# A change to a kernel

A Trainium2 kernel in Tile. Each change is traced through the code before it is run; then its result is given, and at the end why.

## The inputs

From the reference program:

~~~python
D_MODEL = 1024
BATCH = 1
SEQ = 256
DEPTH = 4
N_MIXERS = 3
Q_BLK = 128
EPS = 1e-6
NEG = -1e30
FORCE = 1e4
NSA_HEADS = 16
NSA_DK = 64
NSA_KV = 4
NSA_REP = NSA_HEADS // NSA_KV
CMP_LEN = 32
CMP_STRIDE = 16
CMP_HID = 256
SEL_LEN = 64
SEL_TOPK = 16
WIN = 512
NSA_QW = NSA_HEADS * NSA_DK
NSA_KVW = NSA_KV * NSA_DK
NSA_IN = NSA_QW + 6 * NSA_KVW + 3 * NSA_HEADS
SB_HEADS = 16
SB_DH = D_MODEL // SB_HEADS
DIFF_HEADS = 8
DIFF_DH = D_MODEL // (2 * DIFF_HEADS)
D_FF = 2816
N_A = (DEPTH + 2) // 3
N_B = (DEPTH + 1) // 3
N_C = DEPTH // 3
kernel_name = "hybrid_nsa_stickbreak_diffattn_macaron"
_drawn_inputs = setup_inputs
def setup_inputs(seed: int = 0) -> dict:
    key = jax.random.key(seed)
    ks = jax.random.split(key, 18)
    def nrm(k, shape, s):
        return s * jax.random.normal(k, shape, jnp.float32)
    return {
        'x': nrm(ks[0], (BATCH, SEQ, D_MODEL), 1.0),
        'c': nrm(ks[1], (BATCH, D_MODEL), 1.0),
        'ada_w': nrm(ks[2], (DEPTH, D_MODEL, 9 * D_MODEL), 0.5 * D_MODEL ** -0.5),
        'ada_b': nrm(ks[3], (DEPTH, 9 * D_MODEL), 0.02),
        'norm_g': 1.0 + nrm(ks[4], (DEPTH, 6, D_MODEL), 0.05),
        'ffn_w1': nrm(ks[5], (DEPTH, 2, D_MODEL, 2 * D_FF), D_MODEL ** -0.5),
        'ffn_w2': nrm(ks[6], (DEPTH, 2, D_FF, D_MODEL), D_FF ** -0.5),
        'nsa_w_in': nrm(ks[7], (N_A, D_MODEL, NSA_IN), D_MODEL ** -0.5),
        'nsa_cmp_pe': nrm(ks[8], (N_A, 2, CMP_LEN, NSA_DK), 0.1),
        'nsa_cmp_w1': nrm(ks[9], (N_A, 2, CMP_LEN * NSA_DK, CMP_HID), (CMP_LEN * NSA_DK) ** -0.5),
        'nsa_cmp_w2': nrm(ks[10], (N_A, 2, CMP_HID, NSA_DK), CMP_HID ** -0.5),
        'nsa_w_out': nrm(ks[11], (N_A, NSA_QW, D_MODEL), NSA_QW ** -0.5),
        'sb_w_in': nrm(ks[12], (N_B, D_MODEL, 3 * D_MODEL), D_MODEL ** -0.5),
        'sb_w_out': nrm(ks[13], (N_B, D_MODEL, D_MODEL), D_MODEL ** -0.5),
        'diff_w_in': nrm(ks[14], (N_C, D_MODEL, 3 * D_MODEL), D_MODEL ** -0.5),
        'diff_lam': nrm(ks[15], (N_C, 4, DIFF_DH), 0.1),
        'diff_subln_g': 1.0 + nrm(ks[16], (N_C, 2 * DIFF_DH), 0.05),
        'diff_w_out': nrm(ks[17], (N_C, D_MODEL, D_MODEL), D_MODEL ** -0.5),
    }
def setup_inputs(seed=0):
    import zlib
    import numpy as np
    out = dict(_drawn_inputs(seed))
    spreads = {}
    factors = {}
    for name, (base, spread) in spreads.items():
        noise = np.random.default_rng([zlib.crc32(name.encode()), seed]).standard_normal(out[name].shape)
        drawn = base * np.exp(spread * noise) if base else spread * noise
        out[name] = jnp.asarray(drawn.astype(out[name].dtype))
    for name, factor in factors.items():
        out[name] = (out[name] * factor).astype(out[name].dtype)
    return out
~~~

## The kernel

This version passes the check below. Parts that the changes do not touch are left out, as marked.

~~~python
import math
from contextlib import ExitStack
import concourse.bass as bass
import concourse.tile as tile
from concourse import mybir
from concourse._compat import with_exitstack
from concourse.masks import make_identity
import concourse._compat as _compat
def _warn_once_fixed(msg, *args, **kwargs):
    kwargs.pop("level", None)
    pass
_compat.warn_once_per_call_stack = _warn_once_fixed
_compat.log.warn_once_per_call_stack = _warn_once_fixed
try:
    import concourse.bass as _b
    _b.log.warn_once_per_call_stack = _warn_once_fixed
except Exception:
    pass
FT = mybir.dt.float32
FR = mybir.dt.float32r
BF = mybir.dt.bfloat16
AF = mybir.ActivationFunctionType
OP = mybir.AluOpType
AX = mybir.AxisListType
D = 1024
T = 256
DEPTH = 4
DFF = 2816
EPS = 1e-6
BIG = 1e30
KC = D // 128
NCMP = 15
ROOT_D = 32.0
@with_exitstack
def trunk_kernel(ctx, tc, x, c, ada_w, ada_b, norm_g, ffn_w1, ffn_w2, nsa_w_in, nsa_cmp_pe, nsa_cmp_w1,
# ... lines 36 to 38 left out
    def dap(t, off, ap):
        return bass.AP(tensor=t.tensor, offset=t.offset + off, ap=ap)
    consts = ctx.enter_context(tc.tile_pool(name="consts", bufs=1))
    stream = ctx.enter_context(tc.tile_pool(name="stream", bufs=1))
    work = ctx.enter_context(tc.tile_pool(name="work", bufs=1))
    psum = ctx.enter_context(tc.tile_pool(name="psum", bufs=1, space=bass.MemoryType.PSUM))
    NRAW, NSPLIT, NS2, NBIG = 7, 9, 6, 4
    HELD, HEAD, FIRST, NHB = 3, 2, 3, 6
    RATE = (0.8, 1.0, 0.5)
    AHEAD = 2
    NACC = 5
    ADA_GAP = 4
    def bank(tag, shape, name):
        n = {"acc": 4, "mm": 2, "tp": 2}[tag]
        return psum.tile(shape, FT, name=name, tag=tag, bufs=n)
    def s2(shape, name, dt=FT):
        return work.tile(shape, dt, name=name, tag="s2", bufs=NS2)
    def big(shape, name, dt=FT):
        return work.tile(shape, dt, name=name, tag="big", bufs=NBIG)
    def small(shape, name, bufs=4):
        return work.tile(shape, FT, name=name, tag=name, bufs=bufs)
    slopes = [2.0 ** (-8.0 * (h + 1) / 16) for h in range(16)]
    dslopes = slopes[1::2]
    c8 = consts.tile([8, 128], FT, name="c8")
    nc.sync.dma_start(out=c8, in_=c.rearrange("b (k p) -> (b k) p", p=128))
    cT = consts.tile([128, KC], FT, name="cT")
    ident = consts.tile([128, 128], FT, name="ident")
# ... lines 66 to 69 left out
    ones_col = consts.tile([128, 1], FT, name="ones_col")
    nc.vector.memset(ones_col, 1.0)
    mhalf = consts.tile([128, 4], FT, name="mhalf")
    nc.vector.memset(mhalf, -0.5)
    ones = consts.tile([128, 128], FT, name="ones")
# ... lines 75 to 77 left out
    gT = consts.tile([128, DEPTH * 6 * KC], FT, name="gT")
    abT = consts.tile([128, DEPTH * 72], FT, name="abT")
# ... lines 80 to 86 left out
    def turn_gains():
        while gains:
            ld, o = gains.pop()
            pt = bank("acc", [128, 96], "pt_g")
            nc.tensor.transpose(pt, ld, ident[:96, :96])
            nc.scalar.copy(o, pt)
    xs = [consts.tile([128, D], FT, name=f"x{h}") for h in range(2)]
    after_silu.close()
    yh = consts.tile([128, KC, T], FR, name="yh")
    yl = consts.tile([128, KC, T], FR, name="yl")
    junk = consts.tile([128, 512], BF, name="junk")
    def raw_load(ap, shape, name):
        t = stream.tile([128] + shape, FT, name="raw_" + name, tag="raw", bufs=NRAW)
        aps = ap if isinstance(ap, list) else [(slice(0, 128), ap)]
        for sl, a in aps:
            nc.sync.dma_start(out=t[sl], in_=a)
        return t
    gate_on = []
    def hi_lo(hi, lo, src):
        with ExitStack() as st:
            for ins in gate_on:
                st.enter_context(tc.issue_after(ins))
            nc.scalar.copy(hi, src)
            nc.vector.tensor_sub(lo, src, hi)
    def split_q(ap, name):
        r = raw_load(ap, [2, 512], name)
        hi = stream.tile([128, 2, 512], FR, name="hi_" + name, tag="hi", bufs=NSPLIT)
        lo = stream.tile([128, 2, 512], FR, name="lo_" + name, tag="lo", bufs=NSPLIT)
        for j in range(2):
            a, b = (t[:, j].rearrange("p (r g c) -> p g r c", r=4, g=2) for t in (hi, lo))
            hi_lo(a, b, r[:, j].rearrange("p (g r c) -> p g r c", r=4, g=2))
        ada_pump()
        return [(hi[:, j], lo[:, j]) for j in range(2)]
    def split(ap, shape, name):
        r = raw_load(ap, shape, name)
        hi = stream.tile([128] + shape, FR, name="hi_" + name, tag="hi", bufs=NSPLIT)
        lo = stream.tile([128] + shape, FR, name="lo_" + name, tag="lo", bufs=NSPLIT)
        hi_lo(hi, lo, r)
        ada_pump()
        return hi, lo
    def rows(w, off, ld, k0, nk, ncol):
        return dap(w, off + k0 * 128 * ld, [[ld, 128], [128 * ld, nk], [1, ncol]])
    def split_cols(w, off, ld, ncol, name):
        nk = max(1, min(8, 1024 // ncol))
        res = []
        for k0 in range(0, KC, nk):
            p = split(rows(w, off, ld, k0, nk, ncol), [nk, ncol], name)
            res += [(p[0][:, j], p[1][:, j]) for j in range(nk)]
        return res
    AB, G = {}, {}
    def ada_pieces(i, s, cbs, finish):
        accs = []
        def piece(cb, k0):
            if k0 == 0:
                a = work.tile([128, 512], FT, name="ada_acc", tag="ada_acc", bufs=NACC)
# ... lines 142 to 156 left out
    def row_sums(accs, name):
        p = bank("tp", [128, 512], name)
        for j, a in enumerate(accs):
            nc.tensor.matmul(p[32 * j:32 * j + 32, :], ones[:, 0:32], a, start=True, stop=True)
        return p
    def col_finish(i, s, accs):
        held = []
        def sums():
            p = row_sums(accs, "p_ada")
            rs = s2([128, 512], "ada_r")
            nc.scalar.copy(rs, p)
            c16 = work.tile([16, 128], FT, name="ada_c", tag="ada_c", bufs=1)
            for j in range(4):
                nc.scalar.dma_start(out=c16[4 * j:4 * j + 4, :],
                                    in_=rs[32 * j:32 * j + 1, :].rearrange("a (q c) -> a q c", q=4))
            held.append(c16)
        def columns():
            ab = AB[i, s] = work.tile([128, 2 * KC], FT, name="ab", tag="ab", bufs=3)
            p = bank("tp", [128, 16], "p_adaT")
            nc.tensor.transpose(p, held[0], ident[:16, :16])
            r0, g0 = i * 72 + s * 24, (i * 6 + 2 * s) * 8
            nc.vector.tensor_add(ab[:, 8:16], p[:, 0:8], abT[:, r0:r0 + 8])
            nc.vector.scalar_tensor_tensor(ab[:, 0:8], p[:, 8:16], 1.0, abT[:, r0 + 8:r0 + 16], op0=OP.add, op1=OP.add)
            nc.vector.tensor_mul(ab[:, 0:8], ab[:, 0:8], gT[:, g0:g0 + 8])
        def later():
            sums()
            q = ada["queue"]
            q += [(None, lambda: None)] * (ADA_GAP - len(q))
            q.insert(ADA_GAP, ((i, s, 0), columns))
        return [later]
    def first_columns(cbs):
        if not AB:
            AB[0, 0] = work.tile([128, 2 * KC], FT, name="ab", tag="ab", bufs=3)
        ab = AB[0, 0]
        for cb, a in cbs:
            p = bank("acc" if cb % 2 == 0 else "tp", [128, 4], "p_ada0")
            for j in range(4):
                nc.tensor.matmul(p[:, j:j + 1], a[:, j * 128:(j + 1) * 128], ones_col, start=True, stop=True)
            if cb < 2:
                nc.vector.tensor_add(ab[:, 8 + cb * 4:12 + cb * 4], p, abT[:, cb * 4:cb * 4 + 4])
            else:
                o = ab[:, cb * 4 - 8:cb * 4 - 4]
                nc.vector.scalar_tensor_tensor(o, p, 1.0, abT[:, cb * 4:cb * 4 + 4], op0=OP.add, op1=OP.add)
# ... lines 200 to 202 left out
    def first_sums(cb):
        a = work.tile([128, 512], FT, name="ada_acc", tag="ada_acc", bufs=NACC)
        for k0 in range(0, KC, 2):
            r = raw_load(dap(ada_w, k0 * 128 * 9 * D + cb * 512, [[9 * D, 128], [128 * 9 * D, 2], [1, 512]]),
                         [2, 512], "ada")
            for j in range(2):
                k = k0 + j
                with ExitStack() as st:
                    for ins in summed[-1:]:
                        st.enter_context(tc.issue_after(ins))
                    if k == 0:
                        ins = nc.vector.tensor_scalar(a, r[:, j], cT[:, k:k + 1], None, op0=OP.mult)
                    else:
                        ins = nc.vector.scalar_tensor_tensor(a, r[:, j], cT[:, k:k + 1], a, op0=OP.mult, op1=OP.add)
                summed.append(ins.ins)
        return a
    def gate_finish(i, s, accs):
        def sums():
            g = G[i, s] = work.tile([128, D], FT, name="g", tag="g", bufs=1)
            for n in range(2):
                tc.keep_in_program_order(nc.scalar.dma_start(
                    out=g[:, n * 512:(n + 1) * 512],
                    in_=dap(norm_g, (i * 6 + 2 * s + 1) * D + n * 512, [[0, 128], [1, 512]])))
            for n in range(2):
                p = bank("tp", [128, 512], "p_gate")
                nc.tensor.matmul(p, ones, accs[n], start=True, stop=True)
                o = g[:, n * 512:(n + 1) * 512]
                nc.vector.scalar_tensor_tensor(o, p, ROOT_D * (1.0 if s == 1 else 0.5), o, op0=OP.mult, op1=OP.mult)
        return [sums]
    ada = {"queue": [], "rate": 0.0, "credit": 0.0}
    def ada_add(i, s, cbs):
        ada["queue"] += [((i, s, cbs[0]), f) for f in ada_pieces(i, s, cbs, col_finish if cbs[0] == 0 else gate_finish)]
    aside = set()
    def ada_pump():
        ada["credit"] += ada["rate"]
        n = len(nc.cur_bb.bb.instructions)
        while ada["credit"] >= 1 and ada["queue"]:
            ada["credit"] -= 1
            ada["queue"].pop(0)[1]()
        aside.update(i.name for i in nc.cur_bb.bb.instructions[n:])
    pinned = []
    def pin(f, *args):
        n = len(nc.cur_bb.bb.instructions)
        with ExitStack() as st:
            for ins in pinned:
                st.enter_context(tc.issue_after(ins))
            f(*args)
        pe = [i for i in nc.cur_bb.bb.instructions[n:] if i.engine == mybir.EngineType.PE and i.name not in aside]
        if pe:
            pinned[:] = pe[-1:]
    def ada_flush(i, s, cbs):
        while any(key == (i, s, cbs[0]) for key, _ in ada["queue"]):
            ada["queue"].pop(0)[1]()
    def rstd(ss, name):
        r = small([128, 1], name)
        nc.vector.tensor_scalar(r, ss[:, 0:1], ss[:, 1:2], D * EPS, op0=OP.add, op1=OP.add)
        nc.gpsimd.tensor_tensor(r, r, mhalf[:, 0:1], op=OP.pow)
        return r
    def norm_in(h):
        xt = xs[h]
        ss = small([128, 2], "ssx")
        for n in range(2):
            sq = nc.scalar.activation(junk, xt[:, n * 512:(n + 1) * 512], AF.Square, accum_out=ss[:, n:n + 1])
        return rstd(ss, "rx"), sq
    def turn(xn, n, tag="tp"):
        p = bank(tag, [128, 4, 128], "p_y")
        for j in range(4):
            k = 4 * n + j
            nc.tensor.transpose(p[:, j, :], xn[:, k * 128:(k + 1) * 128], ident)
        return p
    def modulate(ab, p, h, n, vec=False):
        tok = slice(h * 128, (h + 1) * 128)
        y = s2([128, 4, 128], "y")
        for j in range(4):
            k = 4 * n + j
            if vec:
                nc.vector.tensor_scalar(y[:, j, :], p[:, j, :], ab[:, k:k + 1], ab[:, 8 + k:9 + k], op0=OP.mult, op1=OP.add)
            else:
                nc.scalar.activation(y[:, j, :], p[:, j, :], AF.Identity, scale=ab[:, k:k + 1], bias=ab[:, 8 + k:9 + k])
        nc.vector.tensor_copy(yh[:, 4 * n:4 * n + 4, tok], y)
        nc.vector.tensor_sub(yl[:, 4 * n:4 * n + 4, tok], y, yh[:, 4 * n:4 * n + 4, tok])
    def scaled(xn, h, n, r):
        return nc.vector.tensor_scalar(xn[:, n * 512:(n + 1) * 512], xs[h][:, n * 512:(n + 1) * 512], r, ROOT_D,
                                       op0=OP.mult, op1=OP.mult)
    def pre(i, s, h):
        r, sq = norm_in(h)
        xn = big([128, D], "xn")
        for n in range(2):
            xni = scaled(xn, h, n, r)
            modulate(AB[i, s], turn(xn, n), h, n)
        return sq.ins, xni.ins
    def post(i, s, h, f, final=False):
        xt, g = xs[h], G[i, s]
        ss = small([128, 2], "ssf")
        u = big([128, D], "u")
        for n in range(2):
            nc.scalar.activation(junk, f[n], AF.Square, accum_out=ss[:, n:n + 1])
            if n:
                r = rstd(ss, "rf")
            nc.vector.tensor_mul(u[:, n * 512:(n + 1) * 512], f[n], g[:, n * 512:(n + 1) * 512])
        for n in range(2):
            sl = slice(n * 512, (n + 1) * 512)
            nc.vector.scalar_tensor_tensor(xt[:, sl], u[:, sl], r, xt[:, sl], op0=OP.mult, op1=OP.add)
            if final:
                (nc.scalar if n else nc.sync).dma_start(out=out[0, h * 128:(h + 1) * 128, sl], in_=xt[:, sl])
    def mm_w(o, w, cols, ks=range(KC), first=True, last=True):
        for k in ks:
            wh, wl = w[k]
            nc.tensor.matmul(o, cols(wh), yh[:, k, :], start=first and k == 0, stop=False)
            nc.tensor.matmul(o, cols(wh), yl[:, k, :], start=False, stop=False)
            nc.tensor.matmul(o, cols(wl), yh[:, k, :], start=False, stop=last and k == KC - 1)
    def mm_x(o, w, h, cols):
        tok = slice(h * 128, (h + 1) * 128)
        n = len(w)
        for k in range(n):
            wh, wl = w[k]
            nc.tensor.matmul(o, yh[:, k, tok], cols(wh), start=k == 0, stop=False)
            nc.tensor.matmul(o, yh[:, k, tok], cols(wl), start=False, stop=False)
            nc.tensor.matmul(o, yl[:, k, tok], cols(wh), start=False, stop=k == n - 1)
    def mm_acc(acc, lh, ll, w, first, last, ns=(0, 1)):
        wh, wl = w
        for n in ns:
            sl = slice(n * 512, (n + 1) * 512)
            nc.tensor.matmul(acc[n], lh, wh[:, sl], start=first, stop=False)
            nc.tensor.matmul(acc[n], lh, wl[:, sl], start=False, stop=False)
        for n in ns:
            sl = slice(n * 512, (n + 1) * 512)
            nc.tensor.matmul(acc[n], ll, wh[:, sl], start=False, stop=last)
    class Ffn:
        NB = DFF // 256
        def __init__(self, i, a):
            self.off1 = (i * 2 + a) * D * 2 * DFF
            self.off2 = (i * 2 + a) * DFF * D
            self.w1, self.w2, self.accs, self.begun = {}, {}, {}, HEAD
        def up(self, b, gate=None, part=1):
            w = self.w1.setdefault(b, [[], []])
            for k0 in range(len(w[0]), 4 * part + 4, 4):
                for j in range(2):
                    hi, lo = split(rows(ffn_w1, self.off1 + j * DFF + b * 256, 2 * DFF, k0, 4, 256), [4, 256], "w1")
                    w[j] += [(hi[:, k], lo[:, k]) for k in range(4)]
                if gate is not None:
                    gate_on[:] = gate
            gate_on[:] = []
            return w
        def down(self, b):
            if b not in self.w2:
                self.w2[b] = [split(dap(ffn_w2, self.off2 + (2 * b + j) * 128 * D, [[D, 128], [1, D]]), [D], "w2")
                              for j in range(2)]
            return self.w2[b]
        def h_of(self, b):
            return self.hb[:, b % NHB, 0], self.hb[:, b % NHB, 1]
        def gx(self, p, b, h, ks):
            tok = slice(h * 128, (h + 1) * 128)
            wg, wu = self.w1[b]
            for k in ks:
                st, sp = k == 0, k == KC - 1
                nc.tensor.matmul(p[:, 0], yh[:, k, tok], wg[k][0], start=st, stop=False)
                nc.tensor.matmul(p[:, 0], yh[:, k, tok], wg[k][1], start=False, stop=False)
                nc.tensor.matmul(p[:, 1], yh[:, k, tok], wu[k][0], start=False, stop=False)
                nc.tensor.matmul(p[:, 1], yh[:, k, tok], wu[k][1], start=False, stop=False)
                nc.tensor.matmul(p[:, 0], yl[:, k, tok], wg[k][0], start=False, stop=False)
                nc.tensor.matmul(p[:, 1], yl[:, k, tok], wu[k][0], start=False, stop=sp)
        def hx(self, p, b, h):
            tok = slice(h * 128, (h + 1) * 128)
            sg = s2([128, 256], "sg")
            nc.scalar.activation(sg, p[:, 0], AF.Silu)
            nc.vector.tensor_mul(sg, sg, p[:, 1])
            pt = bank("tp", [128, 2, 128], "p_hx")
            for cc in range(2):
                nc.tensor.transpose(pt[:, cc, :], sg[:, cc * 128:(cc + 1) * 128], ident)
            hh, hl = self.h_of(b)
            nc.scalar.copy(hh[:, :, tok], pt)
            nc.vector.tensor_sub(hl[:, :, tok], pt, hh[:, :, tok])
        def new_hb(self):
            self.hb = work.tile([128, NHB, 2, 2, T], FR, name="hb", tag="qkv", bufs=1)
        def head(self, h, gate):
            if h == 0:
                self.new_hb()
            for b in range(HEAD):
                if b and h == 0:
                    yield
                if b:
                    gate_on[:] = gate
                self.up(b, gate)
                p = bank("mm", [128, 2, 256], "p_gx")
                self.gx(p, b, h, range(KC))
                self.hx(p, b, h)
            yield
        def first(self):
# ... lines 392 to 403 left out
            def products(b, n):
                for cc in range(2):
                    if not n:
                        ps.append(bank("mm" if b == 0 else "acc", [128, 2, T], "p_gu"))
                    self.gu(ps[2 * b + cc], b, cc, range(KC // 2 * n, KC // 2 * (n + 1)))
                    if n:
                        self.hu(ps[2 * b + cc], b, cc)
            for n in range(2):
                done = summed[-1]
                gate = first_columns([(cb, cbs[cb]) for cb in (n, n + 2)])
                pt = [turn(xn[h], n) for h in range(2)]
                for h in range(2):
                    modulate(AB[0, 0], pt[h], h, n, h == 1)
                gate_on[:] = [gate] if n else [done]
                if n:
                    products(FIRST - 1, 0)
                    for b in range(FIRST):
                        self.up(b)
                        products(b, 1)
                else:
                    for b in range(FIRST - 1):
                        self.up(b, part=0)
# ... lines 426 to 429 left out
                    cbs[3] = first_sums(3)
                    gate_on[:] = [gate]
                    self.up(FIRST - 1, part=0)
            self.begun = FIRST
            return gate
        def f2(self, b, h, ns=(0, 1)):
            if h not in self.accs:
                self.accs[h] = [bank("acc", [128, 512], f"f{h}{n}") for n in range(2)]
            w2, (hh, hl) = self.down(b), self.h_of(b)
            tok = slice(h * 128, (h + 1) * 128)
            for cc in range(2):
                mm_acc(self.accs[h], hh[:, cc, tok], hl[:, cc, tok], w2[cc], b == 0 and cc == 0,
                       b == self.NB - 1 and cc == 1, ns)
        def gu(self, p, b, cc, ks):
            for j, w in enumerate(self.w1[b]):
                mm_w(p[:, j, :], w, lambda t: t[:, cc * 128:(cc + 1) * 128], ks, j == 0, j == 1)
        def hu(self, p, b, cc):
            hh, hl = self.h_of(b)
            sg = s2([128, T], "sg")
            nc.scalar.activation(sg, p[:, 0, :], AF.Silu)
            nc.vector.tensor_mul(sg, sg, p[:, 1, :])
            nc.scalar.copy(hh[:, cc, :], sg)
            nc.vector.tensor_sub(hl[:, cc, :], sg, hh[:, cc, :])
        def f1(self, b, cc):
            self.up(b)
            self.down(b)
            p = bank("mm", [128, 2, T], "p_gu")
            self.gu(p, b, cc, range(KC))
            self.hu(p, b, cc)
        def body(self):
# ... lines 460 to 462 left out
            for b in range(self.begun, self.NB + 1):
                if b < self.NB:
                    self.f1(b, 0)
                for ns in ((0, 1),) if b < self.NB else ((0,), (1,)):
                    self.f2(b - 1, 0, ns)
                if b - 1 < self.NB - HELD:
# ... lines 469 to 471 left out
        def tail(self):
            for n in range(2):
                for b in range(self.NB - HELD, self.NB):
                    self.f2(b, 1, (n,))
    HALVES = [(0, 0), (0, 1), (1, 0), (1, 1)]
    class Mixer:
        def __init__(self, i, lj):
            self.i, self.lj, self.accs, self.w, self.wo = i, lj, {}, {}, {}
        def out_proj(self, part, h, pairs=(0, 1), ns=(0, 1)):
            tok = slice(h * 128, (h + 1) * 128)
            if h not in self.accs:
                self.accs[h] = [bank("acc", [128, 512], f"o{h}{n}") for n in range(2)]
            for k in [4 * part + 2 * j + e for j in pairs for e in range(2)]:
                if k not in self.wo:
                    self.wo[k] = self.out_weight(k)
                mm_acc(self.accs[h], yh[:, k, tok], yl[:, k, tok], self.wo[k], k == 0, k == KC - 1, ns)
        def body(self):
            gens = dict(zip("abcd", [self.attend(part, h, c) for (part, h), c in zip(HALVES, self.late)]))
            for op in self.plan:
                if isinstance(op, str):
                    for g in op:
                        next(gens[g], None)
                else:
                    getattr(self, op[0])(*op[1:])
        def pipeline(self, todo):
            pending = []
            for n, f in enumerate(todo):
                pending.append(f())
                if n + 1 == AHEAD:
                    yield
                if len(pending) > AHEAD:
                    pending.pop(0)()
            for f in pending:
                f()
            yield
        def tail(self):
            self.out_proj(0, 1)
            for n in range(2):
                self.out_proj(1, 1, ns=(n,))
    class Pinned(Mixer):
        def run(self, plan):
            for op in plan.replace("\n", " ").split(";"):
                op, *args = op.split()
                if args and args[0] in "abcd":
                    pin(getattr(self.at[args[0]], op), *map(int, args[1:]))
                else:
                    pin(getattr(self, op), *map(int, args))
        def body(self):
            pinned[:] = []
            self.at = {c: self.Attend(self, *half) for c, half in zip("abcd", HALVES)}
            self.run(self.plan)
        def tail(self):
            self.run(self.rest)
        def weight(self, k):
            gate_on[:] = self.copied
            self.wo[k] = self.out_weight(k)
            gate_on[:] = []
        def o(self, h, k, n=None):
            ns = (0, 1) if n is None else (n,)
            accs = self.accs.setdefault(h, [None, None])
            for m in ns:
                if accs[m] is None:
                    accs[m] = bank("acc", [128, 512], f"o{h}{m}")
            tok = slice(h * 128, (h + 1) * 128)
            mm_acc(accs, yh[:, k, tok], yl[:, k, tok], self.wo[k], k == 0, k == KC - 1, ns)
    def put_o(p, k0, h):
        tok = slice(h * 128, (h + 1) * 128)
        nc.scalar.copy(yh[:, k0:k0 + 4, tok], p)
        nc.vector.tensor_sub(yl[:, k0:k0 + 4, tok], p, yh[:, k0:k0 + 4, tok])
    def evac(i, o, p):
        (nc.scalar.copy if i % 2 else nc.vector.tensor_copy)(o, p)
    chunk = lambda j: (lambda t: t[:, j * 128:(j + 1) * 128])
    def proj_T(o, j0, w, pairs, scale=None):
        for j in pairs:
            p = bank("acc", [128, 2, T], "p_pr")
            for q in range(2):
                mm_w(p[:, q, :], w, chunk(2 * j + q))
            if scale is None:
                evac(j, o[:, j0 + 2 * j:j0 + 2 * j + 2, :], p)
            else:
                nc.scalar.activation(o[:, j0 + 2 * j, :], p[:, 0, :], AF.Copy, scale=scale(j0 + 2 * j))
                nc.vector.tensor_scalar(o[:, j0 + 2 * j + 1, :], p[:, 1, :], scale(j0 + 2 * j + 1), None, op0=OP.mult)
    def proj_N(o, w, ncol, h):
        p = bank("acc", [128, ncol], "p_pn")
        mm_x(p, w, h, lambda t: t[:, :ncol])
        evac(h, o, p)
    def softmax_alibi(h, qk, sc, sl, nsl):
# ... lines 559 to 582 left out
    def transpose4(src, ei):
        n = src(0).shape[-1]
        p = bank("tp", [128, 4, 128], "p_t")
        for j in range(4):
            nc.tensor.transpose(p[:n, j, :], src(j), ident)
        t = s2([128, 4, 128], "pT")
        evac(ei, t[:n], p[:n])
        return t
    qkv_shape = [128, 6 * D]
    class Nsa(Pinned):
        W = D + 6 * 256 + 48
        plan = """gate; q 0 0; gate_T; q 0 2; S a 0; q 0 3; S b 0 0; kc 0 0; S b 0 1; kc 0 1; S a 1; T a 0 0; T a 0 1; kc 1 0;
                  P a 0 0; P a 0 1; kc 1 1; T b 0 0; T b 0 1; q 1 4 0; P b 0 0; T b 0 2; q 1 4 1; P b 0 1; T b 0 3; q 1 5 0;
                  P b 0 2; P b 0 3; S b 1 0; q 1 5 1; T a 1 0; T a 1 1; S b 1 1; hid 0; P a 1 0; P a 1 1; S c 0; hid 1; weight 0;
                  hid 2; weight 1; hid 3; T b 1 0; T b 1 1; weight 2; q 1 2 0; P b 1 0; T b 1 2; q 1 2 1; P b 1 1; T b 1 3; weight 3;
                  cout; q 1 3 0; P b 1 2; P b 1 3; cout_T; T c 0 0; T c 0 1; C a; C b; q 1 3 1; P c 0 0; P c 0 1; S d 0 0; weight 4;
                  D a; S d 0 1; D b; E a; S c 1; E b; weight 5; C c; o 0 0; o 0 1; weight 6; D c; o 0 2; T c 1 0; T c 1 1; E c;
                  S d 1 0; P c 1 0; P c 1 1; put c; o 0 3; weight 7; C d; S d 1 1; T d 0 0; T d 0 1; o 0 4; P d 0 0; T d 0 2; o 0 5;
                  P d 0 1; T d 0 3; o 0 6; P d 0 2; P d 0 3; D d; o 0 7; o 1 0 0; T d 1 0; E d; o 1 1 0; T d 1 1; P d 1 0;
                  o 1 2 0; T d 1 2; P d 1 1; o 1 3 0; T d 1 3; P d 1 2; P d 1 3; put d"""
        rest = """o 1 0 1; o 1 1 1; o 1 2 1; o 1 3 1; o 1 4 0; o 1 5 0; o 1 6 0; o 1 7 0; o 1 4 1; o 1 5 1; o 1 6 1; o 1 7 1"""
        def head(self, h, gate):
            off, W = self.lj * D * self.W, self.W
            if h == 0:
                qkv = work.tile(qkv_shape, FT, name="qkv", tag="qkv", bufs=1)
                self.qT = qkv[:, 0:2048].rearrange("p (j t) -> p j t", t=T)
                self.kT = qkv[:, 2048:3072].rearrange("p (b j t) -> p b j t", b=2, t=T)
                self.v = [qkv[:, 3072 + 512 * j:3584 + 512 * j].rearrange("p (h e) -> p h e", e=256) for j in range(2)]
                self.X = [qkv[:, 4096 + j * 1024:5120 + j * 1024].rearrange("p (m e) -> p m e", e=64) for j in range(2)]
                self.gates = work.tile([128, 2, 16, 3], FT, name="gates", tag="gates", bufs=1)
                self.wkv = []
            tok = slice(h * 128, (h + 1) * 128)
            for j in range(2):
                gate_on[:] = gate
                if h == 0:
                    self.wkv.append(split_cols(nsa_w_in, off + D + 512 * (j + 1), W, 512, "kv"))
                gate_on[:] = []
                p = bank("acc", [128, 512], "p_kv")
                mm_x(p, self.wkv[j], h, lambda t: t)
                kn = s2([128, 256], "kn")
                nc.vector.tensor_copy(kn, p[:, 0:256])
                nc.scalar.copy(self.v[j][:, h, :], p[:, 256:512])
                pt = bank("tp", [128, 2, 128], "p_kt")
                for e in range(2):
                    nc.tensor.transpose(pt[:, e, :], kn[:, e * 128:(e + 1) * 128], ident)
                evac(j, self.kT[:, j, :, tok], pt)
                if h == 0 and j == 0:
                    yield
            yield
        def out_weight(self, k):
            gp, r = divmod(k, 4)
            return split([(slice(64 * e, 64 * e + 64),
                           dap(nsa_w_out, self.lj * D * D + ((2 * gp + e) * 4 + r) * 64 * D, [[D, 64], [1, D]]))
                          for e in range(2)], [D], "wo")
        def load_q(self, gp):
            if gp not in self.w:
                self.w[gp] = []
                for k0 in range(0, KC, 2):
                    self.w[gp] += split_q(rows(nsa_w_in, self.lj * D * self.W + gp * 512, self.W, k0, 2, 512), "q")
        def q(self, gp, part, rows=None):
            self.load_q(gp)
            ks = range(KC) if rows is None else range(KC // 2 * rows, KC // 2 * (rows + 1))
            for r in ((0, 1), None, (2,), (3,), (0,), (1,))[part]:
                if not r % 2 and ks[0] == 0:
                    self.pq = bank("acc", [128, 2, T], "p_pr")
                mm_w(self.pq[:, r % 2, :], self.w[gp], chunk(r), ks)
                if r % 2 and ks[-1] == KC - 1:
                    j = 4 * gp + r
                    nc.scalar.activation(self.qT[:, j - 1, :], self.pq[:, 0, :], AF.Copy, scale=qscale[:, j - 1:j])
                    nc.vector.tensor_scalar(self.qT[:, j, :], self.pq[:, 1, :], qscale[:, j:j + 1], None, op0=OP.mult)
        def compress_in(self):
            self.wc = split_cols(nsa_w_in, self.lj * D * self.W + D, self.W, 512, "kcvc")
            self.peT = peT = work.tile([128, 2, 16], FT, name="peT", tag="peT", bufs=1)
# ... lines 656 to 660 left out
            self.w2c = work.tile([128, 2, 2, 128], FT, name="self.w2c", tag="self.w2c", bufs=1)
# ... lines 662 to 722 left out
        def cout_T(self):
            hT = self.hT
            self.kcmp = work.tile([128, 2, 2, 16], FT, name="kc", tag="kc", bufs=1)
# ... lines 726 to 738 left out
            for gp in range(2):
                vz = self.X[0].rearrange("p m e -> p (m e)")[:, gp * 512:(gp + 1) * 512].rearrange("p (a d) -> p a d", a=8)
                nc.vector.tensor_mul(vz, p[:, gp, None, :].to_broadcast([128, 8, 64]), own[:, :, None].to_broadcast([128, 8, 64]))
                self.vz.append(vz)
        def gate(self):
            gw = split_cols(nsa_w_in, self.lj * D * self.W + self.W - 48, self.W, 48, "gw")
            p = bank("acc", [48, T], "p_g")
            mm_w(p, gw, lambda t: t)
            gt = s2([48, T], "gt")
            nc.scalar.activation(gt, p, AF.Tanh, scale=0.5)
            self.gt = gt
        def gate_T(self):
            gt = self.gt
            pt = bank("tp", [128, 2, 48], "p_gt")
            for h in range(2):
                nc.tensor.transpose(pt[:, h, :], gt[:, h * 128:(h + 1) * 128], ident[:48, :48])
            nc.vector.tensor_scalar(self.gates.rearrange("p h a b -> p h (a b)"), pt, 0.5, 0.5, op0=OP.mult, op1=OP.add)
        class Attend:
            def __init__(self, nsa, gp, h):
                self.nsa, self.gp, self.h = nsa, gp, h
                self.tok, self.K = slice(h * 128, (h + 1) * 128), 128 * (h + 1)
                self.po, self.sc, self.t = None, {}, {}
                self.left = [4 * (h + 1) + 4] * 2
            def add(self, e, cols, v, t):
                if self.po is None:
                    self.po = bank("acc", [128, 4, 128], "p_o")
                first = self.left[e] == 4 * (self.h + 1) + 4
                self.left[e] -= 1
                nc.tensor.matmul(self.po[64 * e:64 * e + 64, cols, :], v, t, start=first, stop=not self.left[e],
                                 skip_group_check=True)
            def S(self, rp, r=None):
                gp, h, K = self.gp, self.h, self.K
                rs = (0, 1) if r is None else (r,)
                if rs[0] == 0:
                    if h:
                        self.sc[rp] = [big([128, 2, 2, K], "sc") for _ in range(2)]
                    else:
                        both = big([128, 2, 2, 2, K], "sc")
                        self.sc[rp] = [both[:, e] for e in range(2)]
# ... lines 778 to 804 left out
            def T(self, rp, n):
                b, kb = divmod(n, self.h + 1)
                p = bank("tp", [128, 2, 2, 128], "p_t")
                for e in range(2):
                    for rr in range(2):
                        nc.tensor.transpose(p[:, e, rr, :], self.sc[rp][e][:, rr, b, kb * 128:(kb + 1) * 128], ident)
                t = self.t[rp, n] = s2([128, 2, 2, 128], "pT")
                self.nsa.copied = [nc.scalar.copy(t, p).ins]
            def P(self, rp, n):
                b, kb = divmod(n, self.h + 1)
                for e in range(2):
                    g = 2 * self.gp + e
                    self.add(e, slice(2 * rp, 2 * rp + 2), self.nsa.v[b][:, kb, g * 64:(g + 1) * 64], self.t[rp, n][:, e])
# ... lines 818 to 835 left out
            def D(self):
                p = bank("tp", [128, 128], "p_ct")
                nc.tensor.transpose(p, self.pc.rearrange("p a n -> p (a n)"), ident)
                self.ct = s2([128, 128], "cT")
                evac(self.h, self.ct, p)
            def E(self):
                for rr in range(4):
                    for e in range(2):
                        self.add(e, rr, self.nsa.vz[self.gp][:, 4 * e + rr, :], self.ct)
                if not any(self.left):
                    self.put()
            def put(self):
                put_o(self.po, 4 * self.gp, self.h)
    class Dense(Mixer):
        late = (False,) * 4
        def head(self, h, gate):
            gate_on[:] = gate
            if h == 0:
                qkv = work.tile(qkv_shape, FT, name="qkv", tag="qkv", bufs=1)
                self.qT = qkv[:, 0:2048].rearrange("p (j t) -> p j t", t=T)
                self.kT = qkv[:, 2048:4096].rearrange("p (j t) -> p j t", t=T)
                self.v = qkv[:, 4096:6144].rearrange("p (h e) -> p h e", e=D)
                self.wv = {}
            for part in range(2):
                gate_on[:] = gate
                self.values(part, h)
                gate_on[:] = []
                if h == 0 and part == 0:
                    yield
            yield
        def columns(self, which, part, name):
            return split_cols(self.w_in, self.lj * D * 3 * D + which * D + part * 512, 3 * D, 512, name)
        def values(self, part, h):
            if part not in self.wv:
                self.wv[part] = self.columns(2, part, "v")
            proj_N(self.v[:, h, part * 512:(part + 1) * 512], self.wv[part], 512, h)
        def proj(self, which, part, pairs=(0, 1)):
            o, sc = ((self.qT, self.q_scale), (self.kT, None))[which]
            if (which, part) not in self.w:
                self.w[which, part] = self.columns(which, part, "qk")
            proj_T(o, 4 * part, self.w[which, part], pairs, sc)
        def out_weight(self, k):
            return split(dap(self.w_out, (self.lj * D + k * 128) * D, [[D, 128], [1, D]]), [D], "wo")
    class Stick(Dense):
        w_in, w_out, table = sb_w_in, sb_w_out, None
        q_scale = staticmethod(lambda j: 0.125)
        plan = [("proj", 1, 0), ("proj", 0, 0), "a", ("proj", 1, 1), "ab", ("proj", 0, 1), "b", "c", "ab",
                ("out_proj", 0, 0), "cc", "d", ("out_proj", 1, 0), "dd"]
        def soft(self, z, diag):
# ... lines 885 to 892 left out
                nc.vector.tensor_mul(t, t, before[:, None, :].to_broadcast([128, 4, 128]))
            hl = big([128, 2, 4, 128], "sp_hl", FR)
            nc.scalar.copy(hl[:, 0], t)
            nc.vector.tensor_sub(hl[:, 1], t, hl[:, 0])
            return hl
        def attend(self, qd, h, _):
            tok = slice(h * 128, (h + 1) * 128)
            po = bank("acc", [128, 4, 128], "p_o")
            half = [slice(0, 64), slice(64, 128)]
            zs, sps = {}, {}
            for kb in range(h, -1, -1):
                z = [bank("tp" if kb != h or (par and not h) else "mm", [128, 4, 128], "p_z") for par in range(2)]
                for j in range(4):
                    for par in range(2):
                        nc.tensor.matmul(z[par][:, j, :], self.kT[half[par], 4 * qd + j, kb * 128:(kb + 1) * 128],
                                         self.qT[half[par], 4 * qd + j, tok], start=j == 0, stop=j == 3)
                zs[kb], sps[kb] = z, [self.soft(z[par], kb == h) for par in range(2)]
            yield
            for kb in range(h, -1, -1):
                a = []
                for par in range(2):
                    z = zs[kb][par]
                    for e in range(2):
                        nc.tensor.matmul(z, ntri, sps[kb][par][:, e], start=False, stop=kb == h and e == 1,
                                         skip_group_check=True)
                    for e in range(2 if kb != h else 0):
                        nc.tensor.matmul(z, nones, sps[h][par][:, e], start=False, stop=e == 1, skip_group_check=True)
                    a.append(s2([128, 4, 128], "sb_a"))
                    nc.scalar.activation(a[par], z, AF.Exp)
                    if kb == h:
                        nc.gpsimd.affine_select(out=a[par], in_=a[par], pattern=[[0, 4], [1, 128]], compare_op=OP.is_gt,
                                                fill=0.0, base=0, channel_multiplier=-1)
                for j in range(4):
                    for par in range(2):
                        hd = 8 * qd + 2 * j + par
                        nc.tensor.matmul(po[half[par], j, :], self.v[:, kb, hd * 64:(hd + 1) * 64], a[par][:, j, :],
                                         start=kb == h and j == 0, stop=kb == 0 and j == 3)
            yield
            put_o(po, 4 * qd, h)
    class Diff(Pinned, Dense):
        w_in, w_out = diff_w_in, diff_w_out
        q_scale = staticmethod(lambda j: 0.125 / dslopes[j])
        plan = """pj 1 0 0; pj 0 0 0; S a 0; pj 1 0 1 0; S b 0; pj 1 0 1 1; pj 0 0 1; S a 1; T a 0; pj 1 1 0 0; P a 0; T b 0; S b 1;
                  pj 1 1 0 1; P b 0; T a 1; pj 0 1 0 0; P a 1; pj 0 1 0 1; S c 0; T b 1; pj 1 1 1 0; P b 1; S d 0; pj 1 1 1 1;
                  T c 0; pj 0 1 1 0; P c 0; weight 0; pj 0 1 1 1; N a; S c 1; T d 0; weight 1; N b; S d 1; P d 0; weight 2; o 0 0;
                  weight 3; T c 1; o 0 1; weight 4; P c 1; T d 1; weight 5; o 0 2; weight 6; P d 1; o 0 3; weight 7; N c;
                  o 1 0 0; o 1 1 0; o 0 4; o 0 5; N d; o 0 6; o 0 7; o 1 2 0; o 1 3 0"""
        rest = """o 1 0 1; o 1 1 1; o 1 2 1; o 1 3 1; o 1 4 0; o 1 5 0; o 1 6 0; o 1 7 0; o 1 4 1; o 1 5 1; o 1 6 1; o 1 7 1"""
        def head(self, h, gate):
            yield from Dense.head(self, h, gate)
            if h == 0:
                self.scalars()
        def scalars(self):
            i, lj = self.i, self.lj
            lam_init = 0.8 - 0.6 * math.exp(-0.3 * i)
            lam = work.tile([128, 4, 64], FT, name="lam", tag="lam", bufs=1)
            tc.keep_in_program_order(nc.scalar.dma_start(out=lam, in_=dap(diff_lam, lj * 256, [[0, 128], [64, 4], [1, 64]])))
            lp = work.tile([128, 2, 64], FT, name="lp", tag="lp", bufs=1)
            nc.vector.tensor_mul(lp, lam[:, 0:4:2, :], lam[:, 1:4:2, :])
            ls = small([128, 2], "ls", 1)
            nc.vector.tensor_reduce(ls, lp, axis=AX.X, op=OP.add)
            nc.scalar.activation(ls, ls, AF.Exp)
            self.nlam = small([128, 1], "nlam", 1)
            nc.vector.tensor_sub(self.nlam, ls[:, 1:2], ls[:, 0:1])
            nc.vector.tensor_scalar(self.nlam, self.nlam, -lam_init, None, op0=OP.add)
            self.sg = work.tile([128, 128], FT, name="subg", tag="subg", bufs=1)
            tc.keep_in_program_order(nc.scalar.dma_start(out=self.sg, in_=dap(diff_subln_g, lj * 128, [[0, 128], [1, 128]])))
            nc.vector.tensor_scalar(self.sg, self.sg, 1.0 - lam_init, None, op0=OP.mult)
        def pj(self, which, part, j, rows=None):
            o, sc = ((self.qT, self.q_scale), (self.kT, None))[which]
            if (which, part) not in self.w:
                self.w[which, part] = self.columns(which, part, "qk")
            ks = range(KC) if rows is None else range(KC // 2 * rows, KC // 2 * (rows + 1))
            if ks[0] == 0:
                self.pp = bank("acc", [128, 2, T], "p_pr")
            p = self.pp
            for q in range(2):
                for k in ks:
                    wh, wl = self.w[which, part][k]
                    c = chunk(2 * j + q)
                    nc.tensor.matmul(p[:, q, :], c(wh), yh[:, k, :], start=k == 0 and q == 0, stop=False, skip_group_check=True)
                    nc.tensor.matmul(p[:, q, :], c(wh), yl[:, k, :], start=False, stop=False, skip_group_check=True)
                    nc.tensor.matmul(p[:, q, :], c(wl), yh[:, k, :], start=False, stop=k == KC - 1, skip_group_check=True)
            if ks[-1] == KC - 1:
                j0 = 4 * part + 2 * j
                if sc is None:
                    evac(j, o[:, j0:j0 + 2, :], p)
                else:
                    nc.scalar.activation(o[:, j0, :], p[:, 0, :], AF.Copy, scale=sc(j0))
                    nc.vector.tensor_scalar(o[:, j0 + 1, :], p[:, 1, :], sc(j0 + 1), None, op0=OP.mult)
        class Attend:
            def __init__(self, diff, hg, h):
                self.diff, self.hg, self.h = diff, hg, h
                self.tok, self.po, self.sc, self.t = slice(h * 128, (h + 1) * 128), None, {}, {}
# ... lines 987 to 1000 left out
            def T(self, hp):
                h, sc = self.h, self.sc[hp]
                p = bank("tp", [128, 2, h + 1, 128], "p_t")
                for e in range(2):
                    for kb in range(h + 1):
                        nc.tensor.transpose(p[:, e, kb, :], sc[:, e, kb * 128:(kb + 1) * 128], ident)
                t = self.t[hp] = s2([128, 2, h + 1, 128], "aT")
                self.diff.copied = [nc.scalar.copy(t, p).ins]
# ... lines 1009 to 1028 left out
            def N(self):
                p = bank("tp", [128, 4, 128], "p_ot")
                for j in range(4):
                    nc.tensor.transpose(p[:, j, :], self.o[:, j, :], ident)
                put_o(p, 4 * self.hg, self.h)
    subs = [(i, s) for i in range(DEPTH) for s in range(3)][:upto]
    def make(n):
        i, s = subs[n]
        ada_add(i, s, [4, 5])
        if s == 0:
            if i == 0:
                ada_add(i, 1, range(4))
            ada_add(i, 2, range(4))
        elif s == 2 and i + 1 < DEPTH:
            ada_add(i + 1, 0, range(4))
            ada_add(i + 1, 1, range(4))
        ada["rate"], ada["credit"] = 0.0, 0.0
        return [Nsa, Stick, Diff][i % 3](i, i // 3) if s == 1 else Ffn(i, s // 2)
    cur = make(0)
    with ExitStack() as st:
        gate = cur.first()
        st.enter_context(tc.issue_after(gate))
        dist = consts.tile([128, T], FT, name="dist")
        nc.gpsimd.iota(dist, pattern=[[1, T]], base=-128, channel_multiplier=-1, allow_small_or_imprecise_dtypes=True)
        nc.gpsimd.affine_select(out=dist, in_=dist, pattern=[[-1, T]], compare_op=OP.is_ge, fill=-BIG, base=128,
                                channel_multiplier=1)
        before = consts.tile([128, 128], FT, name="before")
# ... lines 1056 to 1059 left out
        nones = consts.tile([128, 128], FR, name="nones")
        nc.vector.tensor_copy(nones, nones_f)
        nc.gpsimd.affine_select(out=nones_f, in_=nones_f, pattern=[[-1, 128]], compare_op=OP.is_ge, fill=0.0, base=0,
                                channel_multiplier=1)
        ntri = consts.tile([128, 128], FR, name="ntri")
        nc.vector.tensor_copy(ntri, nones_f)
        cdist, cvalid = [], []
        for h in range(2):
            dc = consts.tile([128, 16], FT, name=f"cdist{h}")
            nc.gpsimd.iota(dc, pattern=[[-16, 16]], base=128 * h - 31, channel_multiplier=1,
                           allow_small_or_imprecise_dtypes=True)
            v = consts.tile([128, 1], FT, name=f"cvalid{h}")
            nc.vector.tensor_scalar(v, dc[:, 0:1], 0.0, None, op0=OP.is_ge)
            nc.gpsimd.affine_select(out=dc, in_=dc, pattern=[[-16, 16]], compare_op=OP.is_ge, fill=BIG,
                                    base=128 * h - 31, channel_multiplier=1)
            cdist.append(dc)
            cvalid.append(v)
        own = consts.tile([128, 8], FT, name="own")
        nc.gpsimd.affine_select(out=own, in_=ones[:, 0:8], pattern=[[-16, 8]], compare_op=OP.is_ge, fill=0.0, base=0,
                                channel_multiplier=1)
        nc.gpsimd.affine_select(out=own, in_=own, pattern=[[16, 8]], compare_op=OP.is_ge, fill=0.0, base=15,
                                channel_multiplier=-1)
        slope_row = consts.tile([128, 16], FT, name="slope_row")
        nslope = consts.tile([128, 16], FT, name="nslope")
        nslope_d = consts.tile([128, 4, 2, 2], FT, name="nslope_d")
        qscale = consts.tile([128, 8], FT, name="qscale")
        for hd, sl in enumerate(slopes):
            nc.gpsimd.memset(slope_row[:, hd:hd + 1], sl)
            nc.gpsimd.memset(nslope[:, hd:hd + 1], -sl)
            g, r = divmod(hd, 4)
            e, ch = g % 2, 4 * (g // 2) + r
            nc.gpsimd.memset(qscale[64 * e:64 * e + 64, ch:ch + 1], 0.125 / sl)
        for hd, sl in enumerate(dslopes):
            nc.gpsimd.memset(nslope_d[:, hd // 2, :, hd % 2], -sl)
    for n, (i, s) in enumerate(subs):
        last = n + 1 == len(subs)
        ada["rate"] = RATE[s]
        cur.body()
        ada_flush(i, s, [4, 5])
        if not last:
            ada_flush(*subs[n + 1], range(4))
        post(i, s, 0, cur.accs[0], last)
        gate = []
        if not last:
            (pin if isinstance(cur, Pinned) else lambda f: f())(lambda: gate.extend(pre(*subs[n + 1], 0)))
        cur.tail()
        accs = cur.accs[1]
        if not last:
            cur = make(n + 1)
            head = cur.head(0, gate)
            next(head)
        post(i, s, 1, accs, last)
        if not last:
            pre(*subs[n + 1], 1)
            for _ in head:
                pass
            for _ in cur.head(1, gate):
                pass
_INS = ['x', 'c', 'ada_w', 'ada_b', 'norm_g', 'ffn_w1', 'ffn_w2', 'nsa_w_in', 'nsa_cmp_pe', 'nsa_cmp_w1',
        'nsa_cmp_w2', 'nsa_w_out', 'sb_w_in', 'sb_w_out', 'diff_w_in', 'diff_lam', 'diff_subln_g', 'diff_w_out']
_OUTS = [((1, 256, 1024), 'float32')]
def kernel(**inputs):
    import numpy as _np
    import concourse.bacc as _bacc
    import concourse.tile as _tile
    from concourse import mybir as _mybir
    from concourse.bass_utils import run_bass_kernel_spmd as _run
    nc = _bacc.Bacc("TRN2", target_bir_lowering=False, num_devices=1)
    arrays, args = {}, []
    for name in _INS:
        a = _np.ascontiguousarray(inputs[name])
        arrays[f"in_{name}_dram"] = a
        args.append(nc.dram_tensor(f"in_{name}_dram", a.shape, _mybir.dt.from_np(a.dtype), kind="ExternalInput").ap())
    for i, (shape, dtype) in enumerate(_OUTS):
        dt = _mybir.dt.from_np(_np.dtype(dtype))
        args.append(nc.dram_tensor(f"out_{i}_dram", shape, dt, kind="ExternalOutput").ap())
    with _tile.TileContext(nc) as tc:
        trunk_kernel(tc, *args)
    r = _run(nc, [arrays], core_ids=[0])
    got = tuple(r.results[0][f"out_{i}_dram"] for i in range(len(_OUTS)))
    return got[0]
~~~

## The check

Each version is built for the chip and then run in the instruction-level simulator with its race detector on. The run must end, and the outputs must be finite and agree with the reference within bounds. A version can fail by a data race, a semaphore race, a deadlock, NaN or inf, wrong values, a read of memory that it has not written, or a refusal by the build. The simulator fills memory that was never written with NaN and refuses most reads of bytes that still belong to an earlier tile. Tile gives a tile its slot at its first write; tiles of one tag take their slots in the order in which the code first writes them, while other ready work may be reordered; a deadlock over slots is found when the kernel is built.

## Change 1, to the kernel above

~~~diff
--- before.py
+++ after.py
@@ -932,11 +932,11 @@
     class Diff(Pinned, Dense):
         w_in, w_out = diff_w_in, diff_w_out
         q_scale = staticmethod(lambda j: 0.125 / dslopes[j])
-        plan = """pj 1 0 0; pj 0 0 0; S a 0; pj 1 0 1 0; S b 0; pj 1 0 1 1; pj 0 0 1; S a 1; T a 0; pj 1 1 0 0; P a 0; T b 0; S b 1;
-                  pj 1 1 0 1; P b 0; T a 1; pj 0 1 0 0; P a 1; pj 0 1 0 1; S c 0; T b 1; pj 1 1 1 0; P b 1; S d 0; pj 1 1 1 1;
-                  T c 0; pj 0 1 1 0; P c 0; weight 0; pj 0 1 1 1; N a; S c 1; T d 0; weight 1; N b; S d 1; P d 0; weight 2; o 0 0;
-                  weight 3; T c 1; o 0 1; weight 4; P c 1; T d 1; weight 5; o 0 2; weight 6; P d 1; o 0 3; weight 7; N c;
-                  o 1 0 0; o 1 1 0; o 0 4; o 0 5; N d; o 0 6; o 0 7; o 1 2 0; o 1 3 0"""
+        plan = """pj 1 0 0; pj 0 0 0; pj 1 0 1 0; S a 0; pj 1 0 1 1; S b 0; pj 0 0 1; pj 1 1 0 0; S a 1; T a 0; pj 1 1 0 1; P a 0;
+                  S b 1; pj 0 1 0 0; T b 0; pj 0 1 0 1; P b 0; T a 1; pj 1 1 1 0; P a 1; S c 0; pj 1 1 1 1; T b 1; S d 0; pj 0 1 1 0;
+                  P b 1; weight 0; pj 0 1 1 1; N a; S c 1; T c 0; weight 1; N b; S d 1; P c 0; T d 0; weight 2; o 0 0; P d 0;
+                  o 0 1; weight 3; o 0 2; weight 4; T c 1; o 0 3; P c 1; weight 5; T d 1; o 1 0 0; weight 6; P d 1; o 1 1 0; N c;
+                  o 1 2 0; weight 7; o 1 3 0; o 0 4; o 0 5; N d; o 0 6; o 0 7"""
         rest = """o 1 0 1; o 1 1 1; o 1 2 1; o 1 3 1; o 1 4 0; o 1 5 0; o 1 6 0; o 1 7 0; o 1 4 1; o 1 5 1; o 1 6 1; o 1 7 1"""
         def head(self, h, gate):
             yield from Dense.head(self, h, gate)
@@ -1101,7 +1101,7 @@
         post(i, s, 0, cur.accs[0], last)
         gate = []
         if not last:
-            (pin if isinstance(cur, Pinned) else lambda f: f())(lambda: gate.extend(pre(*subs[n + 1], 0)))
+            (pin if isinstance(cur, Nsa) else lambda f: f())(lambda: gate.extend(pre(*subs[n + 1], 0)))
         cur.tail()
         accs = cur.accs[1]
         if not last:
~~~

### Trace

1. Hunks in order. Hunk 1 rewrites `Diff.plan`: the same class of ops, new interleaving; it touches tags "acc" (4 banks), "tp", "s2", "big", the "hi"/"lo" rings, and `yh`, `yl`, `qT`, `kT`. `rest` is unchanged. Hunk 2 changes `isinstance(cur, Pinned)` to `isinstance(cur, Nsa)`, so after Diff the call `pre(*subs[n + 1], 0)` is no longer wrapped in `pin`; it touches PE ordering, `pinned`, `gate`, "tp", "big", "s2".

2. Is any op lost or doubled? Counting the new string: S, T and P each have a0, a1, b0, b1, c0, c1, d0, d1; N has a to d; weight has 0 to 7; o 0 has 0 to 7; o 1 has 0 to 3 with n=0. `rest` supplies the n=1 products and n=0 for k=4..7. Every accumulator starts at k=0 (`k == 0` is start) and ends at k=7.

3. Does a split `pj` lose `self.pp`? The halves pair as 1 0 1, 1 1 0, 0 1 0, 1 1 1, 0 1 1, and only S, T, P or weight stands between two halves. No other `pj` overwrites `self.pp`. The `pj` order itself equals the old one.

4. Are Q and K written before scores? S's body is left out; the layout gives hp 0 of group 0 chunks 0,1 and hp 1 chunks 2,3. S a 0 follows pj 1 0 0 and pj 0 0 0. S a 1 follows pj 1 0 1 1 and pj 0 0 1. S c 0 follows pj 1 1 0 1 and pj 0 1 0 1. S c 1 follows pj 1 1 1 1 and pj 0 1 1 1. All inputs exist.

5. Does `put_o` overwrite `yh` under a projection? The last projection is pj 0 1 1 1; N a comes after it. N a and N b precede o 0 0, and N b precedes o 1 0 0. N c (k 4..7, h 0) precedes o 0 4; N d precedes all of `rest`. Each P 1 precedes its N.

6. Weights: o 0 0 follows weight 0..2, o 0 1 the same, o 0 2 and o 0 3 follow weight 3, o 1 2 0 needs weight 2, and o 0 4 follows weight 7. `self.copied` is set by T b 1 before weight 0, an earlier instruction, so the gate makes no cycle. "hi" count: at weight 0 q1 holds 4 tiles plus 1; after pj 0 1 1 1 the q1 tiles go; finally 8 wo tiles of `NSPLIT` 9.

7. "acc" by hand, one `po` bank per half (its allocation is in omitted lines; the old plan held c, d and two o banks, so one each fits four). First: pp alone. Middle: at pj 1 1 1 0 there are a, b, pp: 3. After P b 1: pp only. P c 0: c; o 0 0: c plus 2 is 3; P d 0: 4. P c 1 ends c, since N reads `self.o` and only P stands between. o 1 0 0 then holds d, o00, o01, o10: 4. P d 1 frees d; `rest` opens o11: 4. The first-write order needs no bank whose release lies later.

8. "big" (4): S a 0, S b 0, S a 1 give 3, as before. S b 1 gives b0, a1, b1: 3. S d 0 gives c0, d0. S c 1 gives c0, d0, c1: 3. S d 1, after T c 0, gives d0, c1, d1: 3. Should `self.o` live in this tag, S c 1 has o_b, c0, d0, c1: 4, a level the old plan also reached at S d 0 (o_a, o_b, c0, d0). Scratch inside S and P is left out and not guessed. Statistics kept from S to P would reach 4 at S d 1, the default of `small`.

9. "s2" holds at most two `aT` tiles (T c 0 to P c 0 with T d 0), under 6. "tp" tiles are written and evacuated at once, those of the ada pieces too; pumps follow `split` calls, whose mutual order is unchanged.

10. Hunk 2: without `pin`, does `pre` race? Its transposes read `xn`, which depends on `post` and so on o 0 7. `modulate` writes `yh` token half 0, last read by o 0 7; Tile tracks that WAR. The tail reads only token half 1. Tail matmuls now hang from o 0 7 and may pass the transposes; they use "acc", the transposes "tp", so no slot chain crosses. `gate` is filled through the `f()` branch just as after Stick.

11. PE order for accumulation: tail ops still run through `pin`. Should the transposes slip between matmuls of an open group, they write a "tp" bank, and per the Trainium skill's PSUM page first_mm clears bits only in its own bank and quadrants.

12. Weighing: no fault is established. The riskiest new access is o 1 0 0 taking the fourth "acc" bank while d is open, closed by P c 1 standing before it. Residual doubt lies in the unseen S and P scratch tiles in "big". The forecast is a pass.

Verdict before the run: it passes the check (chance of passing: 87 in 100).

### Result

The version passed the check.

## Why change 1 passed

A near version deadlocked:

~~~text
DeadlockException: Deadlock detected!
Tile o10_15008 (needed by I-15009, InstMatmult from kernel.py::326) is waiting for a slot of tag 'acc' of pool 'psum' (bufs=4); all of that tag's slots are held by o00_14958, o01_14959, p_o_14917, p_o_14991.
Tile raw_w1_15237 (needed by I-15238, InstDMACopy from kernel.py::102) is waiting for a slot of tag 'raw' of pool 'stream' (bufs=7); all of that tag's slots are held by raw_w1_15219, raw_w1_15225, raw_w1_15231, raw_wo_15023, raw_wo_15052, raw_wo_15068, raw_wo_15100.
If the tiles on a line above must be live at the same time, raise bufs= for their tag or give some of them another tag.
  line 1136, in kernel: with _tile.TileContext(nc) as tc:
~~~

From that version to this one:

~~~diff
--- before.py
+++ after.py
@@ -935,8 +935,8 @@
         plan = """pj 1 0 0; pj 0 0 0; pj 1 0 1 0; S a 0; pj 1 0 1 1; S b 0; pj 0 0 1; pj 1 1 0 0; S a 1; T a 0; pj 1 1 0 1; P a 0;
                   S b 1; pj 0 1 0 0; T b 0; pj 0 1 0 1; P b 0; T a 1; pj 1 1 1 0; P a 1; S c 0; pj 1 1 1 1; T b 1; S d 0; pj 0 1 1 0;
-                  P b 1; weight 0; pj 0 1 1 1; N a; T c 0; weight 1; N b; P c 0; T d 0; S c 1; weight 2; o 0 0; S d 1; P d 0;
-                  o 0 1; weight 3; o 1 0 0; o 0 2; T c 1; weight 4; o 0 3; o 1 1 0; P c 1; weight 5; o 1 2 0; T d 1; weight 6; o 1 3 0;
-                  P d 1; N c; weight 7; o 1 0 1; o 1 1 1; o 0 4; o 0 5; N d; o 0 6; o 0 7"""
-        rest = """o 1 2 1; o 1 3 1; o 1 4 0; o 1 5 0; o 1 6 0; o 1 7 0; o 1 4 1; o 1 5 1; o 1 6 1; o 1 7 1"""
+                  P b 1; weight 0; pj 0 1 1 1; N a; S c 1; T c 0; weight 1; N b; S d 1; P c 0; T d 0; weight 2; o 0 0; P d 0;
+                  o 0 1; weight 3; o 0 2; weight 4; T c 1; o 0 3; P c 1; weight 5; T d 1; o 1 0 0; weight 6; P d 1; o 1 1 0; N c;
+                  o 1 2 0; weight 7; o 1 3 0; o 0 4; o 0 5; N d; o 0 6; o 0 7"""
+        rest = """o 1 0 1; o 1 1 1; o 1 2 1; o 1 3 1; o 1 4 0; o 1 5 0; o 1 6 0; o 1 7 0; o 1 4 1; o 1 5 1; o 1 6 1; o 1 7 1"""
         def head(self, h, gate):
             yield from Dense.head(self, h, gate)
~~~

It could most easily have broken at the four "acc" banks (`n = {"acc": 4, "mm": 2, "tp": 2}[tag]`). `mm_acc` for `o 1 0 0` opens o10 while o00 and o01 are still summing, so only two banks remain for `p_o`, o10 and o11.

The near version issued `P c 0`, `o 0 0`, `P d 0`, `o 0 1`, `weight 3`, `o 1 0 0`. The holders the message names match in id order: p_o_14917 (likely c), o00_14958, o01_14959, p_o_14991 (likely d). Tile o10_15008 is a fifth. `P c 1`, the last writer of c's bank, stood behind `o 1 0 0`, and `pin` chains PE work with `issue_after`, so c could not finish first.

The raw line is likely a consequence. Its four raw_wo tiles have ids above 15009, so they are likely `weight 4` to `weight 7`, whose splits `gate_on[:] = self.copied` ties to copies of later T steps.

This version puts `P c 1` before `o 1 0 0`: d, o00, o01 and o10 make four. `P d 1` then precedes `o 1 0 1` in `rest`, so o11 takes d's bank. The rule, slots handed out at first write within `bufs`, comes from the text of the check, the code and the message. The exact release of `po` after P is in left-out lines.

The trace in hindsight. Step 7 decided it; its counts of 3, 3, 4, 4 and 4 recount correctly, and the near version's message agrees with its picture of one bank each for c and d.

In step 9's "at most two `aT` tiles (T c 0 to P c 0 with T d 0)" the bound holds, but the overlap given for it is false: `P c 0` precedes `T d 0`, and every T meets its own P before the next T, so one `aT` tile is awaiting its P at a time. Six slots suffice either way.

Steps 4, 7 and 8 rested on left-out S and P lines. The pass settles the doubt about scratch in "big", and hunk 2's unpinned `pre`, for the build and the simulator; a chip was not run.

To carry over. When a hand-written, pinned plan is reordered, list the live tiles of each slot-limited tag at every op that opens a new accumulator. Check that the op ending some holder's use stands earlier in the same chain.
